# A change to a kernel

A Trainium2 kernel in Tile. Each change is traced through the code before it is run; then its result is given, and at the end why.

## The reference

~~~python
import numpy as np
def setup_inputs():
    batch, heads, seq, dim = 8, 12, 512, 64
    depth = int(np.log2(seq))
    return {
        "Q": np.random.randn(batch, heads, seq, dim).astype(np.float32),
        "K": np.random.randn(batch, heads, seq, dim).astype(np.float32),
        "V": np.random.randn(batch, heads, seq, dim).astype(np.float32),
    }
def reference(Q: np.ndarray, K: np.ndarray, V: np.ndarray) -> np.ndarray:
    batch, heads, seq, dim = Q.shape
    scale = 1.0 / np.sqrt(dim)
    mask = np.zeros((seq, seq))
    for i in range(seq):
        mask[i, i] = 1
        parent = i
        while parent > 0:
            parent = (parent - 1) // 2
            mask[i, parent] = 1
    scores = np.einsum('bhqd,bhkd->bhqk', Q, K) * scale
    scores = scores + (1 - mask) * (-1e9)
    weights = np.exp(scores - np.max(scores, axis=-1, keepdims=True))
    weights = weights / (np.sum(weights, axis=-1, keepdims=True) + 1e-10)
    return np.einsum('bhqk,bhkd->bhqd', weights, V).astype(np.float32)
import numpy as _np_drawn
_drawn = setup_inputs
def setup_inputs():
    _np_drawn.random.seed(105976188)
    return _drawn()
~~~

## The kernel

This version passes the check below.

~~~python
from contextlib import ExitStack
import numpy as np
import ml_dtypes
import concourse.bass as bass
import concourse.tile as tile
from concourse import bass_utils, mybir
from concourse._compat import with_exitstack
CODE = 2048.0
CODE_ROWS = 40
LOADED_ROWS = 48
NOUT = 10
BEHIND = 8
UNITS = (
    ("A", 3), ("B", 3), ("L", 3), ("L", 1), ("A", 0), ("B", 0),
    ("T", 3), ("T", 1), ("T", 0), ("T", 2),
    ("A", 1), ("B", 1), ("L", 0), ("L", 2), ("A", 2), ("B", 2),
)
ROWS = {"T": 0, "L": 32, "A": 64, "B": 96}
TOP = 6
TILE2 = (2, 10, 12, 0)
SELF = (2, 3, 2, 3)
ORDER = (2, 0, 3, 1)
PLACE = (1, 3, 0, 2)
KEY_SLOTS = ((3, 0), (1, 2))
def _nodes(u0):
    return np.concatenate(
        [4 * (ROWS[kind] + np.arange(32)) + t for kind, t in UNITS[u0:u0 + 4]]
    )
def _path(n):
    return [1.0 if c == "1" else -1.0 for c in bin(n + 1)[3:]]
def _mask_codes():
    k1 = np.zeros((64, 128), np.float32)
    q1 = np.zeros((64, 4, 4, 32), np.float32)
    k2 = np.zeros((64, 128), np.float32)
    q2 = np.zeros((64, 4, 4, 32), np.float32)
    def key(codes, row, bits, col, node):
        path = _path(node)
        assert len(path) <= bits
        codes[row:row + len(path), col] = np.array(path) * CODE
        codes[row + bits, col] = -len(path) * CODE
    def query(codes, row, bits, col, node):
        path = _path(node)[:bits]
        codes[(slice(row, row + len(path)),) + col] = path
        codes[(row + bits,) + col] = 1.0
    for c, node in enumerate(_nodes(TOP)):
        key(k1, 0, 7, c, node)
    for t in range(4):
        for c, node in enumerate(_nodes(TILE2[t])):
            key(k2, 10 * t, 9, c, node)
        for p in range(128):
            node = 4 * p + t
            col = (p % 4, PLACE[t], p // 4)
            query(q1, 0, 7, col, node)
            if p >= 32:
                query(q2, 10 * (SELF[t] if p < 64 else t), 9, col, node)
    return np.concatenate([k1, q1.reshape(64, -1), k2, q2.reshape(64, -1)], axis=1)
def _permutations():
    eye = np.eye(128, dtype=np.float32)
    blocks = []
    for block in (0, 1, 0, 2, 3):
        rows = [32 * h + 8 * block + c for c in range(8) for h in range(4)]
        blocks.append(eye[:, rows])
    return np.concatenate([eye] + blocks, axis=1)
@with_exitstack
def kernel_body(
    ctx: ExitStack,
    tc: tile.TileContext,
    Q: bass.AP,
    K: bass.AP,
    V: bass.AP,
    out: bass.AP,
):
    nc = tc.nc
    B, H, S, D = Q.shape
    P = nc.NUM_PARTITIONS
    assert S == 512 and D == 64 and P == 128 and (B * H) % 8 == 0
    scale = float(1.0 / np.sqrt(D))
    NH = B * H
    KB = 8
    GP = KB // 2
    NG = NH // KB
    NP = NG * GP
    fp32 = mybir.dt.float32
    bf16 = mybir.dt.bfloat16
    u32 = mybir.dt.uint32
    AF = mybir.ActivationFunctionType
    ALU = mybir.AluOpType
    Kc = K.rearrange("b h (p s) d -> (b h p) (s d)", s=16)
    Qc = Q.rearrange("b h (p s) d -> (b h p) (s d)", s=16)
    Vr = V.rearrange("b h (p t) d -> p (b h) (t d)", t=4)
    Or = out.rearrange("b h (p t) d -> p (b h) (t d)", t=4)
    perm_dram = nc.inline_tensor(_permutations().astype(ml_dtypes.bfloat16), name="tree_eye")
    code_dram = nc.inline_tensor(
        _mask_codes()[0:LOADED_ROWS].astype(ml_dtypes.bfloat16), name="tree_codes"
    )
    ctx.enter_context(tc.manual_schedule())
    consts = ctx.enter_context(tc.tile_pool(name="consts", bufs=1))
    loads = ctx.enter_context(tc.tile_pool(name="loads", bufs=3))
    beside = ctx.enter_context(tc.tile_pool(name="beside", bufs=2))
    work = ctx.enter_context(tc.tile_pool(name="work", bufs=2))
    etpool = ctx.enter_context(tc.tile_pool(name="etpool", bufs=3))
    small = ctx.enter_context(tc.tile_pool(name="small", bufs=4))
    opool = ctx.enter_context(tc.tile_pool(name="opool", bufs=NOUT))
    psS = ctx.enter_context(tc.tile_pool(name="psS", bufs=1, space=bass.MemoryType.PSUM))
    psT = ctx.enter_context(tc.tile_pool(name="psT", bufs=2, space=bass.MemoryType.PSUM))
    psO = ctx.enter_context(tc.tile_pool(name="psO", bufs=1, space=bass.MemoryType.PSUM))
    ptile = consts.tile([P, 288], bf16)
    codes = consts.tile([P, 1280], bf16)
    first = {name: opool.tile([P, 2, 16, D], fp32, name="of") for name in "KQ"}
    def first_load(eng, name, a):
        src = {"K": Kc, "Q": Qc}[name]
        return eng.dma_start(
            out=first[name][:, a, :, :].rearrange("p s d -> p (s d)"),
            in_=src[P * a:P * a + P, :],
        )
    first_load(nc.sync, "K", 0)
    first_load(nc.scalar, "K", 1)
    nc.sync.dma_start(out=ptile[:, :], in_=perm_dram.ap())
    first_load(nc.scalar, "Q", 1)
    first_load(nc.sync, "Q", 0)
    nc.sync.dma_start(out=codes[0:LOADED_ROWS, :], in_=code_dram.ap())
    eye = ptile[:, 0:128]
    def perm(start):
        return bass.AP(
            ptile.tensor, ptile[:, 128 + 32 * start:129 + 32 * start].offset,
            [list(ptile[:, :].ap[0]), [32 * (3 - start), 2], [1, 64]],
        )
    perms = (perm(1), perm(0))
    k1code = codes[:, 0:128]
    q1code = codes[:, 128:640]
    k2code = codes[:, 640:768]
    q2code = codes[:, 768:1280]
    idle = consts.tile([P, 512], bf16)
    nc.vector.memset(idle[:, :], 0.0)
    warm = small.tile([P, 1], fp32, name="warm")
    nc.vector.memset(warm[:, :], 0.0)
    nc.scalar.activation(out=warm[:, :], in_=warm[:, :], func=AF.Exp, scale=scale)
    NV = 3
    NE = 3
    vts, e2s = [], []
    for n in range(NE):
        e2_n = consts.tile([P, 2, 4, 128], bf16, name=f"e2_{n}")
        nc.vector.memset(e2_n[:, :, :, 0:32], 0.0)
        e2s.append(e2_n)
    for n in range(NV):
        vt_n = consts.tile([P, KB, 5, D + 2], bf16, name=f"vt{n}")
        nc.vector.memset(vt_n[:, :, :, D:D + 1], 1.0)
        vts.append(vt_n)
    ksts, qsts, vsts, kbs, qbs, kts, qts = {}, {}, {}, {}, {}, {}, {}
    pss, obs, ets, ofs = {}, {}, {}, {}
    def load_coarse(kept, name, src, g):
        kept[g] = loads.tile([P, 2, 16, D], bf16, name=name)
        rows = src[32 * KB * g:32 * KB * (g + 1), :]
        return nc.gpsimd.dma_start(
            out=kept[g][:, :, :, :].rearrange("p a s d -> p a (s d)"),
            in_=rows.rearrange("(a r) c -> r a c", a=2),
        )
    def load_k(g):
        return load_coarse(ksts, "kst", Kc, g)
    def load_q(g):
        return load_coarse(qsts, "qst", Qc, g)
    def load_v(g):
        vsts[g] = loads.tile([P, KB, 4, D], bf16, name="vst")
        return nc.gpsimd.dma_start(
            out=vsts[g][:, :, :, :].rearrange("p h t d -> p h (t d)"),
            in_=Vr[:, KB * g:KB * (g + 1), :],
        )
    def put_beside(copy, g, name, halves=(0, 2)):
        kept, out = {"K": (ksts, kbs), "Q": (qsts, qbs)}[name]
        if g not in out:
            out[g] = beside.tile([P, 16, 2, D], bf16, name=name + "b")
        lo, hi = halves
        dst = out[g][:, :, lo:hi, :].rearrange("p s a d -> p a s d")
        if g == 0:
            return copy(out=dst, in_=first[name][:, lo:hi, :, :])
        copy(out=dst, in_=kept[g][:, lo:hi, :, :])
    def spread(copy, g, part):
        vt, vst = vts[g % NV][:, :, :, :].bitcast(u32), vsts[g][:, :, :, :].bitcast(u32)
        w = D // 2
        if part < 4:
            tile0, slot, step = ((1, 3, -3), (1, 1, 1), (2, 0, 3), (2, 2, -1))[part]
            src = vst[32:64, :, slot, :]
            src = bass.AP(
                src.tensor, src.offset, [list(src.ap[0]), list(src.ap[1]), [step * w, 2], [1, w]]
            )
            dst = vt[32 * part:32 * part + 32, :, tile0:tile0 + 3:2, 0:w]
        elif part < 6:
            r = part - 4
            src = vst[64:128, :, 1 - r:4 - r:2, :]
            dst = vt[64 * r:64 * r + 64, :, 2 - r:5 - r:2, 0:w]
        else:
            j = part - 6
            src = vst[0:32, :, UNITS[TOP + j][1], :]
            dst = vt[32 * j:32 * j + 32, :, 0, 0:w]
        return copy(out=dst, in_=src)
    def transpose(g, j):
        if j < 2:
            ps = psT.tile([P, 8, 8, 4, 4], bf16, name="pt")
            for b, t in enumerate(KEY_SLOTS[j]):
                for k in range(4):
                    nc.tensor.transpose(
                        out=ps[:, 4 * b:4 * b + 4, :, k, :].rearrange("p u c h -> p (u c) h"),
                        in_=kbs[g][:, 4 * k + t, :, :].rearrange("p a d -> p (a d)"),
                        identity=perms[b],
                    )
        else:
            ps = psT.tile([P, 2, 4, 4, 32], bf16, name="pt")
            for kk in range(2):
                for t in range(4):
                    nc.tensor.transpose(
                        out=ps[:, kk, :, PLACE[t], :],
                        in_=qbs[g][:, 4 * (2 * (j - 2) + kk) + t, :, :].rearrange("p a d -> p (a d)"),
                        identity=eye,
                    )
        pss[g, j] = ps
    def evac(g, j):
        ps = pss.pop((g, j))
        if j < 2:
            if j == 0:
                kts[g] = work.tile([P, 16, 128], bf16, name="kt")
            src = ps[:, :, :, :, :].rearrange("p (x u) c k h -> p x u (c k h)", x=2)
            base = kts[g][:, :, :]
            def dst(first_unit, x, y):
                return bass.AP(
                    base.tensor, base[:, first_unit:first_unit + 1, :].offset,
                    [list(base.ap[0]), [128 * x, 2], [128 * y, 2], [1, 128]],
                )
            nc.vector.tensor_copy(out=dst((0, 10)[j], 4, 1), in_=src[:, :, 2:4, :])
            nc.vector.tensor_copy(out=dst((2, 3)[j], 6, 4), in_=src[:, :, 0:2, :])
        else:
            if j == 2:
                qts[g] = work.tile([P, 4, 4, 128], bf16, name="qt")
            nc.vector.tensor_copy(
                out=qts[g][:, 2 * (j - 2):2 * (j - 1), :, :].rearrange("p k h n -> p (k h n)"),
                in_=ps[:, :, :, :, :].rearrange("p k h t c -> p (k h t c)"),
            )
    def keys(i, a, u):
        g, x = divmod(i, GP)
        return kts[g][64 * a:64 * a + 64, :, :].rearrange("p u (j h) -> p (u j) h", h=4)[
            :, 32 * u:32 * u + 128, x
        ]
    def queries(i, a, lo, hi):
        g, x = divmod(i, GP)
        return qts[g][64 * a:64 * a + 64, :, x, lo // 4:hi // 4]
    def columns(whole, lo, hi):
        return whole.rearrange("p (k n) -> p k n", k=4)[:, :, lo // 4:hi // 4]
    def scores1(i):
        sp = psS.tile([P, 2, 512], fp32, name="s1")
        for a in range(2):
            rows = slice(64 * a, 64 * a + CODE_ROWS)
            nc.tensor.matmul(
                out=sp[:, a, :], lhsT=k1code[rows, :], rhs=q1code[rows, :], start=True, stop=False
            )
        for a in range(2):
            nc.tensor.matmul(
                out=columns(sp[:, a, :], 0, 512), lhsT=keys(i, a, TOP),
                rhs=queries(i, a, 0, 512), start=False, stop=True,
            )
        et = etpool.tile([P, 2, 4, 128], bf16, name="e1")
        nc.scalar.activation(
            out=et[:, :, :, :].rearrange("p a t (c k) -> p a (t c) k", k=4),
            in_=sp[:, :, :].rearrange("p a (k n) -> p a n k", k=4),
            func=AF.Exp, scale=scale,
        )
        ets[i] = et
    def scores2(i):
        sp = psS.tile([P, 2, 512], fp32, name="s2")
        for a in range(2):
            rows = slice(64 * a, 64 * a + CODE_ROWS)
            nc.tensor.matmul(
                out=columns(sp[:, a, :], 32, 512), lhsT=k2code[rows, :],
                rhs=columns(q2code[rows, :], 32, 512), start=True, stop=False,
            )
        for t, lo, hi in ((2, 32, 192), (0, 192, 256), (3, 288, 448), (1, 448, 512)):
            for a in range(2):
                nc.tensor.matmul(
                    out=columns(sp[:, a, :], lo, hi), lhsT=keys(i, a, TILE2[t]),
                    rhs=queries(i, a, lo, hi), start=False, stop=t == 1,
                )
        e2 = e2s[i % NE]
        src = sp[:, :, :].rearrange("p a (k t c) -> p a t c k", k=4, t=4)
        for a in range(2):
            nc.scalar.activation(
                out=e2[:, a, :, 32:128].rearrange("p t (c k) -> p t c k", k=4),
                in_=src[:, a, :, 8:32, :], func=AF.Exp, scale=scale,
            )
    def values(i):
        g, x = divmod(i, GP)
        if i < NP - 1:
            obs[i] = ob = psO.tile([P, 2, 512], fp32, name="ob")
        else:
            obs[i] = ob = psS.tile([P, 2, 512], fp32, name="s1")
        e1, e2, vt = ets.pop(i), e2s[i % NE], vts[g % NV]
        def product(e, a, t, tile_v, lo=0, hi=128, **flags):
            nc.tensor.matmul(
                out=ob[lo:hi, a, 65 * t:65 * t + 65],
                lhsT=e[:, a, PLACE[t], lo:hi],
                rhs=vt[:, GP * a + x, tile_v, 0:D + 1],
                **flags,
            )
        def halves(a):
            for t in (0, 1):
                product(e2, a, t, 1 + SELF[t], 0, 64, start=False, stop=t == 1)
                product(e2, a, t, 1 + t, 64, 128, start=False, stop=t == 1)
        for a in range(2):
            for t in range(4):
                product(e1, a, t, 0, start=t == 0, stop=False)
            for t in (2, 3):
                product(e2, a, t, 1 + t, start=False, stop=False)
            if i == NP - 1:
                halves(a)
        if i < NP - 1:
            for a in range(2):
                halves(a)
    def norm(i):
        g, x = divmod(i, GP)
        if x == 0:
            ofs[g] = opool.tile([P, 2, GP, 4, D], fp32, name="of")
        o4 = obs.pop(i)[:, :, 0:260].rearrange("p a (t c) -> p a t c", c=D + 1)
        rec = small.tile([P, 2, 4, 1], fp32, name="rec")
        for a, n in ((0, 2),) if i < NP - 1 else ((0, 1), (1, 1)):
            nc.vector.reciprocal(out=rec[:, a:a + n, :, :], in_=o4[:, a:a + n, :, D:D + 1])
            nc.vector.tensor_tensor(
                out=ofs[g][:, a:a + n, x, :, :],
                in0=o4[:, a:a + n, :, 0:D],
                in1=rec[:, a:a + n, :, :].to_broadcast([P, n, 4, D]),
                op=ALU.mult,
            )
    def store(eng, g, a):
        h = KB * g + GP * a
        return eng.dma_start(
            out=Or[:, h:h + GP, :],
            in_=ofs[g][:, a, :, :, :].rearrange("p h t d -> p h (t d)"),
        )
    def store_pair(eng, i, a=0, n=2):
        g, x = divmod(i, GP)
        h = KB * g + GP * a + x
        return eng.dma_start(
            out=Or[:, h:h + GP * (n - 1) + 1:GP, :],
            in_=ofs[g][:, a:a + n, x, :, :].rearrange("p h t d -> p h (t d)"),
        )
    def spread_all(copy, g, parts):
        for part in parts:
            spread(copy, g, part)
    def pool_program():
        yield -1, load_v, 0
        for g in (1, 2):
            yield -1, load_k, g
            yield -1, load_q, g
            yield -1, load_v, g
        yield -1, load_k, 3
        yield -1, load_q, 3
        yield -1, spread_pool, 0
        stored = 0
        for g in range(1, NG):
            yield 4 * g - 8, beside_q, g
            yield 4 * g - 8, spread_pool, g
            if g + 2 < NG:
                yield 4 * g - 3, load_v, g + 2
            if g + 3 < NG:
                yield 4 * g - 3, load_k, g + 3
                yield 4 * g - 3, load_q, g + 3
            while stored < g + 3 - BEHIND:
                for a in range(2):
                    yield 4 * stored + 5, store, (stored, a)
                stored += 1
        for g in range(stored, NG - 1):
            for a in range(2):
                yield 4 * g + 5, store, (g, a)
        for x in range(3):
            yield NP - 3 + x, store_pair, NP - 4 + x
    def beside_q(g):
        put_beside(nc.gpsimd.tensor_copy, g, "Q")
    POOL_PARTS = (6, 7, 8, 9, 4, 5)
    VECTOR_PARTS = (0, 1, 2, 3)
    def spread_pool(g):
        spread_all(nc.gpsimd.tensor_copy, g, POOL_PARTS if g else ())
    program = list(pool_program())
    def pool(i):
        while program and program[0][0] <= i:
            _, f, g = program.pop(0)
            if f is store:
                f(nc.gpsimd, *g)
            elif f is store_pair:
                f(nc.gpsimd, g)
            else:
                f(g)
    def spin(name, n):
        pool, tile_name = (psS, "s1") if name == "s1" else (psO, "ob")
        tile = pool.tile([P, 2, 512], fp32, name=tile_name)
        for _ in range(n):
            nc.tensor.matmul(
                out=tile[:, 0, :], lhsT=idle[:, 0:128], rhs=idle[:, :], start=True, stop=True
            )
    def turn_of(g, j):
        early = {1: (2, 3, 3, 3), 2: (5, 6, 7, 7), 3: (9, 10, 11, 11), 4: (12, 13, 14, 15)}
        return early[g][j] if g in early else 4 * (g - 1) + j
    def beside_turn(g):
        return {1: 1, 2: 4, 3: 8, 4: 11}.get(g, 4 * (g - 1) - 1)
    def spread_turns(g):
        return {0: (0, 0, 0, 0), 1: (4, 4, 4, 4)}.get(g, tuple(4 * g - 3 + n for n in range(4)))
    pool(-1)
    spin("s1", 12)
    for lo, copy in ((0, nc.vector.tensor_copy), (1, nc.scalar.copy)):
        put_beside(copy, 0, "K", (lo, lo + 1))
    for lo, copy in ((1, nc.scalar.copy), (0, nc.vector.tensor_copy)):
        put_beside(copy, 0, "Q", (lo, lo + 1))
    nc.scalar.copy(out=codes[64:64 + CODE_ROWS, :], in_=codes[0:CODE_ROWS, :])
    for j in range(4):
        transpose(0, j)
        evac(0, j)
    for i in range(NP + 1):
        if i < NP:
            scores1(i)
            scores2(i)
        steps = [(g, j) for g in range(1, NG) for j in range(4) if turn_of(g, j) == i]
        for n, (g, j) in enumerate(steps):
            transpose(g, j)
            evac(g, j)
            if n == 0 and i >= 1:
                values(i - 1)
                norm(i - 1)
        if not steps and i >= 1:
            values(i - 1)
            norm(i - 1)
        if i == 0:
            spread_all(nc.scalar.copy, 0, (4, 5))
            spread_all(nc.vector.tensor_copy, 0, (6, 7, 8, 9, 0, 1, 2, 3))
        for g in range(1, NG):
            for part, turn in zip(VECTOR_PARTS, spread_turns(g)):
                if turn == i:
                    spread(nc.vector.tensor_copy, g, part)
            if beside_turn(g) == i:
                put_beside(nc.vector.tensor_copy, g, "K")
        pool(i)
    assert not program
    store_pair(nc.sync, NP - 1, 0, 1)
    store_pair(nc.scalar, NP - 1, 1, 1)
_INS = ['Q', 'K', 'V']
_OUTS = [((8, 12, 512, 64), 'float32')]
def kernel(**inputs):
    import numpy as _np
    import concourse.bacc as _bacc
    import concourse.tile as _tile
    from concourse import mybir as _mybir
    from concourse.bass_utils import run_bass_kernel_spmd as _run
    nc = _bacc.Bacc("TRN2", target_bir_lowering=False, num_devices=1)
    arrays, args = {}, []
    for name in _INS:
        a = _np.ascontiguousarray(inputs[name])
        if a.dtype.kind in "iu":
            a = a.astype(_np.int64)
        arrays[f"in_{name}_dram"] = a
        args.append(nc.dram_tensor(f"in_{name}_dram", a.shape, _mybir.dt.from_np(a.dtype), kind="ExternalInput").ap())
    for i, (shape, dtype) in enumerate(_OUTS):
        dt = _mybir.dt.from_np(_np.dtype(dtype))
        args.append(nc.dram_tensor(f"out_{i}_dram", shape, dt, kind="ExternalOutput").ap())
    with _tile.TileContext(nc) as tc:
        kernel_body(tc, *args)
    r = _run(nc, [arrays], core_ids=[0])
    got = tuple(r.results[0][f"out_{i}_dram"] for i in range(len(_OUTS)))
    return got[0]
~~~

## The check

Each version is built for the chip and then run in the instruction-level simulator with its race detector on. The run must end, and the outputs must be finite and agree with the reference within bounds. A version can fail by a data race, a semaphore race, a deadlock, NaN or inf, wrong values, a read of memory that it has not written, or a refusal by the build. The simulator fills memory that was never written with NaN and refuses most reads of bytes that still belong to an earlier tile. Tile gives a tile its slot at its first write; tiles of one tag take their slots in the order in which the code first writes them, while other ready work may be reordered; a deadlock over slots is found when the kernel is built.

## Change 1, to the kernel above

~~~diff
--- before.py
+++ after.py
@@ -96,7 +96,6 @@
     ctx.enter_context(tc.manual_schedule())
     consts = ctx.enter_context(tc.tile_pool(name="consts", bufs=1))
     loads = ctx.enter_context(tc.tile_pool(name="loads", bufs=3))
-    beside = ctx.enter_context(tc.tile_pool(name="beside", bufs=2))
     work = ctx.enter_context(tc.tile_pool(name="work", bufs=2))
     etpool = ctx.enter_context(tc.tile_pool(name="etpool", bufs=3))
     small = ctx.enter_context(tc.tile_pool(name="small", bufs=4))
@@ -146,7 +145,7 @@
         vt_n = consts.tile([P, KB, 5, D + 2], bf16, name=f"vt{n}")
         nc.vector.memset(vt_n[:, :, :, D:D + 1], 1.0)
         vts.append(vt_n)
-    ksts, qsts, vsts, kbs, qbs, kts, qts = {}, {}, {}, {}, {}, {}, {}
+    ksts, qsts, vsts, kts, qts = {}, {}, {}, {}, {}
     pss, obs, ets, ofs = {}, {}, {}, {}
     def load_coarse(kept, name, src, g):
         kept[g] = loads.tile([P, 2, 16, D], bf16, name=name)
@@ -165,15 +164,9 @@
             out=vsts[g][:, :, :, :].rearrange("p h t d -> p h (t d)"),
             in_=Vr[:, KB * g:KB * (g + 1), :],
         )
-    def put_beside(copy, g, name, halves=(0, 2)):
-        kept, out = {"K": (ksts, kbs), "Q": (qsts, qbs)}[name]
-        if g not in out:
-            out[g] = beside.tile([P, 16, 2, D], bf16, name=name + "b")
-        lo, hi = halves
-        dst = out[g][:, :, lo:hi, :].rearrange("p s a d -> p a s d")
-        if g == 0:
-            return copy(out=dst, in_=first[name][:, lo:hi, :, :])
-        copy(out=dst, in_=kept[g][:, lo:hi, :, :])
+    def cast_first(copy, name, a):
+        kept = {"K": ksts, "Q": qsts}[name]
+        copy(out=kept[0][:, a, :, :], in_=first[name][:, a, :, :])
     def spread(copy, g, part):
         vt, vst = vts[g % NV][:, :, :, :].bitcast(u32), vsts[g][:, :, :, :].bitcast(u32)
         w = D // 2
@@ -198,20 +191,23 @@
             ps = psT.tile([P, 8, 8, 4, 4], bf16, name="pt")
             for b, t in enumerate(KEY_SLOTS[j]):
                 for k in range(4):
-                    nc.tensor.transpose(
-                        out=ps[:, 4 * b:4 * b + 4, :, k, :].rearrange("p u c h -> p (u c) h"),
-                        in_=kbs[g][:, 4 * k + t, :, :].rearrange("p a d -> p (a d)"),
-                        identity=perms[b],
-                    )
+                    for a in range(2):
+                        half = slice(64 * a, 64 * a + 64)
+                        nc.tensor.transpose(
+                            out=ps[half, 4 * b:4 * b + 4, :, k, :].rearrange("p u c h -> p (u c) h"),
+                            in_=ksts[g][:, a, 4 * k + t, :],
+                            identity=perms[b],
+                        )
         else:
             ps = psT.tile([P, 2, 4, 4, 32], bf16, name="pt")
             for kk in range(2):
                 for t in range(4):
-                    nc.tensor.transpose(
-                        out=ps[:, kk, :, PLACE[t], :],
-                        in_=qbs[g][:, 4 * (2 * (j - 2) + kk) + t, :, :].rearrange("p a d -> p (a d)"),
-                        identity=eye,
-                    )
+                    for a in range(2):
+                        nc.tensor.transpose(
+                            out=ps[64 * a:64 * a + 64, kk, :, PLACE[t], :],
+                            in_=qsts[g][:, a, 4 * (2 * (j - 2) + kk) + t, :],
+                            identity=eye,
+                        )
         pss[g, j] = ps
     def evac(g, j):
         ps = pss.pop((g, j))
@@ -353,7 +349,6 @@
         yield -1, spread_pool, 0
         stored = 0
         for g in range(1, NG):
-            yield 4 * g - 8, beside_q, g
             yield 4 * g - 8, spread_pool, g
             if g + 2 < NG:
                 yield 4 * g - 3, load_v, g + 2
@@ -369,10 +364,8 @@
                 yield 4 * g + 5, store, (g, a)
         for x in range(3):
             yield NP - 3 + x, store_pair, NP - 4 + x
-    def beside_q(g):
-        put_beside(nc.gpsimd.tensor_copy, g, "Q")
-    POOL_PARTS = (6, 7, 8, 9, 4, 5)
-    VECTOR_PARTS = (0, 1, 2, 3)
+    POOL_PARTS = (6, 7, 8, 9, 4, 5, 3)
+    VECTOR_PARTS = (0, 1, 2)
     def spread_pool(g):
         spread_all(nc.gpsimd.tensor_copy, g, POOL_PARTS if g else ())
     program = list(pool_program())
@@ -393,22 +386,27 @@
                 out=tile[:, 0, :], lhsT=idle[:, 0:128], rhs=idle[:, :], start=True, stop=True
             )
     def turn_of(g, j):
-        early = {1: (2, 3, 3, 3), 2: (5, 6, 7, 7), 3: (9, 10, 11, 11), 4: (12, 13, 14, 15)}
-        return early[g][j] if g in early else 4 * (g - 1) + j
-    def beside_turn(g):
-        return {1: 1, 2: 4, 3: 8, 4: 11}.get(g, 4 * (g - 1) - 1)
+        early = {1: (2, 2, 3, 3), 2: (5, 6, 6, 7), 3: (9, 10, 10, 11), 4: (12, 13, 13, 14)}
+        return early[g][j] if g in early else 4 * (g - 1) + j - 1
     def spread_turns(g):
-        return {0: (0, 0, 0, 0), 1: (4, 4, 4, 4)}.get(g, tuple(4 * g - 3 + n for n in range(4)))
+        return {0: (0, 0, 0), 1: (4, 4, 4)}.get(g, tuple(4 * g - 3 + n for n in range(3)))
+    ksts[0] = loads.tile([P, 2, 16, D], bf16, name="kst")
+    qsts[0] = loads.tile([P, 2, 16, D], bf16, name="qst")
     pool(-1)
     spin("s1", 12)
-    for lo, copy in ((0, nc.vector.tensor_copy), (1, nc.scalar.copy)):
-        put_beside(copy, 0, "K", (lo, lo + 1))
-    for lo, copy in ((1, nc.scalar.copy), (0, nc.vector.tensor_copy)):
-        put_beside(copy, 0, "Q", (lo, lo + 1))
-    nc.scalar.copy(out=codes[64:64 + CODE_ROWS, :], in_=codes[0:CODE_ROWS, :])
-    for j in range(4):
+    cast_first(nc.vector.tensor_copy, "K", 0)
+    cast_first(nc.scalar.copy, "K", 1)
+    for j in range(2):
         transpose(0, j)
         evac(0, j)
+    spin("s1", 7)
+    nc.scalar.copy(out=codes[64:64 + CODE_ROWS, :], in_=codes[0:CODE_ROWS, :])
+    cast_first(nc.scalar.copy, "Q", 1)
+    cast_first(nc.vector.tensor_copy, "Q", 0)
+    for j in range(2, 4):
+        transpose(0, j)
+        evac(0, j)
+    spin("ob", 2)
     for i in range(NP + 1):
         if i < NP:
             scores1(i)
@@ -426,12 +424,11 @@
         if i == 0:
             spread_all(nc.scalar.copy, 0, (4, 5))
             spread_all(nc.vector.tensor_copy, 0, (6, 7, 8, 9, 0, 1, 2, 3))
+            spin("ob", 4)
         for g in range(1, NG):
             for part, turn in zip(VECTOR_PARTS, spread_turns(g)):
                 if turn == i:
                     spread(nc.vector.tensor_copy, g, part)
-            if beside_turn(g) == i:
-                put_beside(nc.vector.tensor_copy, g, "K")
         pool(i)
     assert not program
     store_pair(nc.sync, NP - 1, 0, 1)
~~~

### Trace

1. The diff, hunk by hunk.
- Hunk 1 removes pool `beside` (tags `Kb`, `Qb`, 2 × 4 KiB per partition each).
- Hunk 2 removes the dictionaries `kbs`, `qbs`.
- Hunk 3 replaces `put_beside` by `cast_first`, which copies `first[name][:, a]` (fp32) into `ksts[0]` or `qsts[0]` (bf16).
- Hunk 4 splits each transpose into two over `a`. The input is `ksts[g]` or `qsts[g]`, `[128, 64]`, and the output is 64 partitions of a `pt` tile, starting at 0 or 64.
- Hunk 5 removes `beside_q` from the Pool program.
- Hunk 6 moves spread part 3 from VectorE to GpSimd.
- Hunk 7 changes `turn_of` and `spread_turns`, creates `ksts[0]` and `qsts[0]` in `loads` under tags `kst` and `qst` (`bufs=3`), reorders the prologue, and adds `spin("s1", 7)` and `spin("ob", 2)`.
- Hunk 8 adds `spin("ob", 4)` at `i == 0` and removes the K `put_beside`.

2. The new names `ksts[0]` and `qsts[0]`: who writes them, and when do they get a slot? The lines run in this order:

`ksts[0] = loads.tile([P, 2, 16, D], bf16, name="kst")`
`pool(-1)`
`cast_first(nc.vector.tensor_copy, "K", 0)`

The `tile()` call takes no slot; the first write does. `pool(-1)` pops every entry with turn ≤ -1: `load_v 0`, then `load_k`, `load_q`, `load_v` for g = 1 and 2, then `load_k 3`, `load_q 3`, `spread_pool 0` (no parts), and `spread_pool 1` (turn -4). It stops at `load_v 3`, turn 1. First writes under tag `kst`, in code order:
- first: `ksts[1]`, by `load_k(1)`, one slot of three;
- second: `ksts[2]`, by `load_k(2)`;
- third: `ksts[3]`, by `load_k(3)`, the last free slot;
- fourth: `ksts[0]`, by `cast_first`, with no slot free.

Tag `qst` has the same sequence, 1, 2, 3, 0. In the passing code group 0 never used these tags: `put_beside` read `first[name]` and wrote a `beside` tile, so three loads filled exactly three slots.

3. Can one of the three slots be released before `ksts[0]` is needed? A release follows all readers of the tile. With `put_beside` gone, the only reader of `ksts[g]` is `in_=ksts[g][:, a, 4 * k + t, :]` in `transpose(g, 0)` and `transpose(g, 1)`. For g = 1 these stand at turns 2 and 2, for g = 2 at turns 5 and 6, for g = 3 at turns 9 and 10. Each writes a new tile `psT.tile(..., name="pt")`. The first `pt` tile in code order is the one of `transpose(0, 0)`, so every later `pt` tile is first written after it. The chain is:
- `cast_first("K", 0)` needs a `kst` slot;
- a slot needs the release of `ksts[1]`, `ksts[2]` or `ksts[3]`;
- each release needs `transpose(g, 0)` and `transpose(g, 1)` with g ≥ 1;
- those need `transpose(0, 0)` to have written its `pt` tile first;
- `transpose(0, 0)` reads `ksts[0]`, which `cast_first` writes.

The chain closes on itself. It rests on the first-write order of tags `kst` and `pt` only, so reordering other ready work does not open it. TensorE could not overtake either: `tc.manual_schedule()` makes each engine issue its instructions in the order in which the kernel wrote them. For `qst` the same cycle runs through `transpose(0, 2)` and `transpose(1, 2)`, `transpose(1, 3)` at turn 3.

4. Legality and values of the split transposes, which are traced before scheduling. The data operand is 64 contiguous bf16 values on 128 partitions in SBUF. The output starts at PSUM partition 0 or 64, both permitted column positions. Both halves use rows 0 to 127 and write one bank in different quadrants. The Trainium skill, "PSUM — Partial Sum Buffer", states that different column tiles may access one bank at once, and that a 2-byte transpose overwrites and lands correctly where innermost runs are even and 4-byte aligned. The key output has runs of 4 elements at offsets that are multiples of 4, and the query output has runs of 32. The old input `p (a d)` put element `(a, d)` on partition `64a + d`; the new output puts it on the same partition. No printed line or stated rule makes these operands illegal. The checks inside `nc.tensor.transpose` are not printed.

5. The new turns against `work` (`bufs=2`) and the readers. `evac(g, 0)` writes `kts[g]` and needs the slot of `kts[g-2]`, last read at `i = 4g - 5`.
- g = 2: written at turn 5, `kts[0]` last read at 3.
- g = 5: turns 15, 16, 17, 18; `kts[3]` is last read at `i = 15` by `scores2(15)`, which the loop issues before `transpose(5, 0)`.
- g = 11: turns 39 to 42, first use at `scores1(44)`.

`qts[g]` is first written at j = 2, two turns after `qts[g-2]` ends for g ≥ 5. Group 1 is complete at turn 3, before `scores1(4)`. These turns hold.

6. Waits that left with `put_beside`. `load_k(4)` is issued at turn 1 and formerly took the slot that the copy at `beside_turn(1) == 1` freed. It now needs a release by transposes at turn 2, which holds the Pool queue longer. Behind it stands `spread_pool 2`, first needed by `values(8)`, so this delay alone forms no second cycle.

7. Spread part 3 on GpSimd copies `vst[32:64]` to `vt[96:128]` as uint32, SBUF to SBUF, with no PSUM operand. For g ≥ 1, `POOL_PARTS` and `VECTOR_PARTS` together cover 0 to 9; for g = 0 the two `spread_all` calls do. `spread_pool g` is issued at turn 4g - 7 for g ≥ 2, behind the previous group's loads, and the last reader of the same `vt`, `values(4g - 9)`, is issued at turn 4g - 8. Whether a GpSimd copy may shift from quadrant 1 to quadrant 3, the Trainium skill does not say.

8. The spins and the moved copy. They reuse tags `s1` and `ob`, so PSUM stays at 2 + 2 + 2 + 2 = 8 banks. They read `idle`, zeroed by `nc.vector.memset(idle[:, :], 0.0)`, and nothing reads their tiles. `spin("ob", 4)` precedes `values(0)` at turn 1, whose first product per bank has `start=t == 0`. The copy into `codes[64:104]` still precedes `scores1(0)`. SBUF shrinks by 16 KiB per partition.

9. Weighing. Steps 4 to 8 find no definite fault, with the builder's transpose checks and the GpSimd shift left open. The cycle of steps 2 and 3 is certain on every schedule: four tiles of tag `kst` compete for three slots, the one needed first is written last, and no holder can be released without it. A slot deadlock is found when the kernel is built, so no value, race or unwritten read should be reached. The forecast is a deadlock reported at build, at `cast_first` waiting for a `kst` slot.

Verdict before the run: it deadlocks (chance of passing: 4 in 100).

### Result

The version deadlocked.

~~~text
DeadlockException: Deadlock detected!
Tile kst_111 (needed by I-152, InstTensorCopy from kernel.py::169) is waiting for a slot of tag 'kst' (without tag= or offset=, a tile's tag is its name) of pool 'loads' (bufs=3); all of that tag's slots are held by kst_115, kst_121, kst_127.
Tile vst_323 (needed by I-324, InstDMACopy from kernel.py::163) is waiting for a slot of tag 'vst' (without tag= or offset=, a tile's tag is its name) of pool 'loads' (bufs=3); all of that tag's slots are held by vst_113, vst_119, vst_125.
If the tiles on a line above must be live at the same time, raise bufs= for their tag or give some of them another tag.
  line 455, in kernel: with _tile.TileContext(nc) as tc:
~~~

## Trying a fix

Steps 2 and 3 found this fault: kst_111 is ksts[0], written by I-152 in cast_first, and kst_115, kst_121, kst_127 are groups 1 to 3. The vst_323 line is load_v(3), blocked behind the same cycle. Tags kst and qst each need a fourth slot.

~~~diff
--- before.py
+++ after.py
@@ -96,5 +96,5 @@
     ctx.enter_context(tc.manual_schedule())
     consts = ctx.enter_context(tc.tile_pool(name="consts", bufs=1))
-    loads = ctx.enter_context(tc.tile_pool(name="loads", bufs=3))
+    loads = ctx.enter_context(tc.tile_pool(name="loads", bufs=4))
     work = ctx.enter_context(tc.tile_pool(name="work", bufs=2))
     etpool = ctx.enter_context(tc.tile_pool(name="etpool", bufs=3))
~~~

Four slots hold groups 1, 2, 3 and 0 of kst and of qst, so cast_first and transpose(0, 0) can go on. load_k(4) at turn 1 then takes the slot of group 0, read only before the loop. Three tags of 4 KiB add 12 KiB per partition, below the 16 KiB that beside gave up. Left open are faults hidden so far: the build's checks after scheduling on the split transposes and a race in the new order. Chance of passing: 88 in 100.

The patched version passed the check.

The run confirms the cure for the check: the build ends and the outputs agree; the patched version was not run on a chip. The patch keeps the change and spends 12 of the 16 KiB that it freed. "Tags kst and qst each need a fourth slot" is too strong: group 0's casts, placed before `pool(-1)`, should also open the cycle, which was not run. By the code the fourth `vst` slot is no part of the cure, since the cycles run through `kst` and `qst` only; no run without it was made.

## Why change 1 failed

The rule comes from the check's statement: a tile gets its slot at its first write, in code order within its tag, so the prefetch loads of `pool(-1)` come before the tile that the prologue needs first. `yield -1, load_k, 3` also stood in the passing kernel, where group 0 went from `first` into `beside` and took no `kst` slot.

On a chip. The build stops while the instructions are being ordered, so no program exists and nothing reaches a chip.

The trace in hindsight. Steps 2 and 3 decided it, by the real cause. Step 7 is false for the last group: "issued at turn 4g - 7 for g ≥ 2" holds for g = 2 to 10. Group 10 yields no loads, so `spread_pool 11` is issued at turn 36, still after `values(35)` in that turn. The `qst` cycle of step 3 is not named in the message; the patched version does not have it. Step 4 rested on unprinted checks in `nc.tensor.transpose`. The patched version keeps the split transposes and part 3 on GpSimd, which settles both doubts for the build and the simulator, not for the chip.

To carry over. When a change adds a tile to a tag that prefetch loads already fill, list that tag's first writes in code order against `bufs`, and check that the tile needed first gets a slot without waiting on readers that depend on it.
